# A change to a kernel

A Trainium2 kernel in raw Bass. Each change is traced through the code before it is run; then its result is given, and at the end why.

## The inputs

From the reference program:

~~~python
D_MODEL = 1024
BATCH = 1
SEQ = 256
DEPTH = 2
EPS = 1e-6
A_GROUPS = 4
A_GROUP_DIM = 128
A_CHUNK = 128
A_WIDTH = A_GROUPS * A_GROUP_DIM
B_WINDOWS = (2, 4, 8, 16)
B_GROUPS = 4
B_GROUP_DIM = 128
B_WIDTH = B_GROUPS * B_GROUP_DIM
C_HEADS = 8
C_HEAD = 64
C_WIDTH = C_HEADS * C_HEAD
C_DECAY_LORA = 64
C_AAA_LORA = 64
C_GATE_LORA = 128
C_LORA = C_DECAY_LORA + C_AAA_LORA + C_GATE_LORA
C_PROJ = 3 * C_WIDTH + C_LORA
C_GN_EPS = 64e-5
D_HEADS = 8
D_HEAD = 64
D_WIDTH = D_HEADS * D_HEAD
D_GROUPS = 2
D_STATE = 128
D_CONV = 4
D_CHUNK = 128
D_CONV_DIM = D_WIDTH + 2 * D_GROUPS * D_STATE
N_BRANCH = 4
BRANCH_WIDTH = 512
IN_SPLITS = (2 * A_WIDTH, B_WIDTH, C_PROJ, D_WIDTH, D_CONV_DIM, D_HEADS, N_BRANCH * D_MODEL)
IN_DIM = sum(IN_SPLITS)
D_FF = 3584
N_EXPERTS = 8
TOP_K = 2
N_DENSE = (DEPTH + 1) // 2
N_MOE = DEPTH // 2
kernel_name = 'hybrid_gated_4mixer_moe_trunk'
F32 = jnp.float32
~~~

The reference program's inputs, by name, type and shape:

~~~text
x: float32 [1, 256, 1024]
norm_mix_g: float32 [2, 1024]
w_in: float32 [2, 1024, 8968]
a_ln_g: float32 [2, 512]
a_ln_b: float32 [2, 512]
a_w_s: float32 [2, 4, 128, 128]
a_b_s: float32 [2, 4, 128]
b_w_pool: float32 [2, 4, 128, 128]
b_scale: float32 [2, 512]
c_mix: float32 [2, 1792]
c_w0: float32 [2, 512]
c_w2: float32 [2, 64, 512]
c_a0: float32 [2, 512]
c_a2: float32 [2, 64, 512]
c_g2: float32 [2, 128, 512]
c_k_k: float32 [2, 512]
c_k_a: float32 [2, 512]
c_r_k: float32 [2, 8, 64]
c_ln_g: float32 [2, 512]
c_ln_b: float32 [2, 512]
d_conv_w: float32 [2, 4, 1024]
d_conv_b: float32 [2, 1024]
d_dt_bias: float32 [2, 8]
d_a_log: float32 [2, 8]
d_skip: float32 [2, 8]
d_norm_g: float32 [2, 512]
w_branch: float32 [2, 4, 512, 1024]
w_out: float32 [2, 1024, 1024]
norm_ffn_g: float32 [2, 1024]
ffn_w_gate: float32 [1, 1024, 3584]
ffn_w_up: float32 [1, 1024, 3584]
ffn_w_down: float32 [1, 3584, 1024]
moe_router: float32 [1, 1024, 8]
moe_w_gate: float32 [1, 8, 1024, 3584]
moe_w_up: float32 [1, 8, 1024, 3584]
moe_w_down: float32 [1, 8, 3584, 1024]
norm_final_g: float32 [1024]
~~~

## The kernel

This version passes the check below. Parts that the changes do not touch are left out, as marked.

~~~python
from contextlib import ExitStack
import concourse.bass as bass
from concourse import mybir
F32 = mybir.dt.float32
F32R = mybir.dt.float32r
ALU = mybir.AluOpType
ACT = mybir.ActivationFunctionType
AX_X = mybir.AxisListType.X
P = 128
T = 256
D = 1024
DT = D // P
L = 2
NCH = T // P
# ... lines 15 to 17 left out
H = 8
# ... lines 19 to 28 left out
FLOOR = 1e-24
# ... lines 30 to 33 left out
N_SLOTS = 5
HALF = 1024
MERGE_ORDER = [0, 1, 3, 2]
# ... lines 37 to 49 stand in the diff
N_GU = FT
N_DOWN = DT * FT // BLK
# ... lines 52 to 69 left out
CC, _n = {}, 0
for _name, _k in CC_LIST:
    CC[_name] = _n
    _n += _k
NCC = _n
# ... lines 75 to 81 left out
NSW = _n
NREP = 3 * 512
# ... lines 84 to 93 stand in the diff
    for _v in range(LEVELS):
        _b = _r0 + 6 * _v
        if _v:
            M_USES += [(f"z0{_v - 1}{_c}", (_b - 2) % 4), (f"z1{_v - 1}{_c}", (_b - 1) % 4)]
        M_USES += [(f"t0{_v}{_c}", _b % 4), (f"t1{_v}{_c}", (_b + 1) % 4)]
        _n = "x" if _v < LEVELS - 1 else "z"
        M_USES += [(f"{_n}0{_v}{_c}", (_b + 2) % 4), (f"{_n}1{_v}{_c}", (_b + 3) % 4)]
# ... lines 101 to 107 stand in the diff
    G_USES += [(("gate", _s, 0), 0), (("gate", _s, 1), 1), (("pj", _s, 0), 2), (("pj", _s, 1), 3)]
G_USES += [(("gate", 6, 0), 0), (("gate", 6, 1), 1), (("gate", 7, 0), 2), (("gate", 7, 1), 3),
# ... lines 110 to 113 left out
    for stage, bank in uses:
        total[bank] += 1
        assert stage not in plan
# ... lines 117 to 119 left out
SIDE_AT, _n = {}, 0
for _name, _k in SIDE:
    SIDE_AT[_name] = (_n, _n + _k)
    _n += _k
SIDE_END = _n
G_PLAN, G_TOTAL = bank_plan(G_USES)
def trunk(nc, x_in, stream, pp_in, cc_in, sw_in, rep_in, out):
    with ExitStack() as ctx:
        def sb(name, shape):
            return ctx.enter_context(nc.sbuf_tensor(name, shape, F32))
        def sem(name):
            return ctx.enter_context(nc.semaphore(name))
        x = sb("x", [P, DT, T])
        h_at = -(-nc.sbuf_base // 32) * 32
        h = sb("h", [P, DT, T])
        h_high = ctx.enter_context(nc.sbuf_tensor("h_high", [P, DT, T], F32R))
        ring_at = -(-nc.sbuf_base // 32) * 32
# ... lines 137 to 142 stand in the diff
        rstd = sb("rstd", [P, T])
        rms = sb("rms", [P, T])
        small = sb("small", [P, 256])
        arena_at = -(-nc.sbuf_base // 32) * 32
        arena = sb("arena", [P, 31336])
        def part(name, at, shape):
# ... lines 149 to 154 left out
        def tiles(at, n, w=T):
            return area(at, n * w).rearrange("p (n t) -> p n t", n=n)
# ... lines 157 to 162 left out
        def along(ap, w):
            return ap.unsqueeze(2).to_broadcast([ap.shape[0], ap.shape[1], w])
        ident, ones, heads = const("ident"), const("ones"), const("heads")
# ... lines 166 to 195 left out
        nb = tiles(15976, 4)
        ka = tiles(17000, 4)
# ... lines 198 to 205 left out
        tt = tiles(9744, H, P)
        bv = tiles(10792, 4)
        gg = tiles(11816, 4)
        oo = tiles(6144, 4)
        dif = tiles(20072, CT)
        w_log, c_sum, aa, kk = (tiles(20072 + i * 1024, 4) for i in range(4))
# ... lines 212 to 217 stand in the diff
        mg = [tiles(12840, 2), tiles(13352, 2), h[:, 4:6, :], h[:, 6:8, :]]
        mg_low = [part("mg_low0", 12840, [2, T]), part("mg_low1", 13352, [2, T])]
        mg_low += [nc.alloc_sbuf_tensor_at(f"mg_low{i}", [P, 2, T], F32R, offset=h_at + 4 * 512 * i) for i in (2, 3)]
        mg_high = part("mg_high", 15976, [DT, T])
        def sg_of(step, i):
            return area(4096 + 512 * i, 512) if step == STEPS - 1 else sg[:, i, :]
# ... lines 224 to 268 left out
        v_seq = sem("v_seq")
# ... lines 270 to 272 left out
        S = {n: sem(n) for n in (
            "conv_done conv_silu dt_raw dt_exp cs_ready seg_ready seg_exp "
            "mt_ready d_endraw d_endexp xde_ready er_ready csc_ready yd_ready ydsq "
            "v_stats v_std vn_ready wm_ready ya_ready pooled zc_mixed lora_ready "
# ... lines 277 to 283 stand in the diff
            eng.wait_ge(m_filled[bank], l * M_TOTAL[bank] + n)
        def m_free(eng, l, stage):
            bank, n = M_PLAN[stage]
            if l * M_TOTAL[bank] + n > 1:
                eng.wait_ge(m_drained[bank], l * M_TOTAL[bank] + n - 1)
        def m_done(eng, l, stage):
            bank, n = M_PLAN[stage]
            eng.wait_ge(m_drained[bank], l * M_TOTAL[bank] + n)
# ... lines 292 to 298 left out
        def mb(stage):
            return mbank[M_PLAN[stage][0]]
# ... lines 301 to 334 left out
            def add(self, ins, s):
                ins.then_inc(s, 1)
                self.n[id(s)] = self.n.get(id(s), 0) + 1
            def step(self, ins, s=None):
                s = s or self.own
                self.add(ins, s)
                self.eng.wait_ge(s, self.n[id(s)])
        block = ctx.enter_context(nc.Block())
        @block.sync
        def _(sp):
            first = CC["ident"]
            sp.dma_start(x[:, :, :], x_in).then_inc(x_loaded, 16)
            sp.dma_start(cc[:, 0:first], cc_in[:, 0:first]).then_inc(consts_in, 16)
            sp.dma_start(pp[:, :, :], pp_in).then_inc(consts_in, 16)
            for s in range(RING):
                sp.dma_start(ring[:, s, :], stream[s]).then_inc(landed[s], 16)
                if s == 1:
                    sp.dma_start(sw[:, :], sw_in[0]).then_inc(layer_in, 16)
                    sp.dma_start(cc[:, first:N_KEPT], cc_in[:, first:N_KEPT]).then_inc(all_consts_in, 16)
                    counts = cc_in[:, CC["count"]:CC["count"] + 4 * T].rearrange("p (g t) -> p g t", g=4)
                    sp.dma_start(early[:, :, :], counts[:, :, 0:EARLY]).then_inc(all_consts_in, 16)
                    sp.dma_start(rep[:, :], rep_in[0]).then_inc(layer_in, 16)
# ... lines 357 to 373 left out
        def _(pe):
            pe.wait_ge(consts_in, 32)
            def mm(o, a, b, start=True, stop=True):
                return pe.matmul(o, a, b, start=start, stop=stop, skip_group_check=True)
# ... lines 378 to 384 left out
            def fill(l, stage, last):
                last.then_inc(m_filled[M_PLAN[stage][0]], 1)
            def feature_sum(l, stage, mat, src, n, scale=1):
                m_free(pe, l, stage)
                for j in range(n):
                    last = mm(mb(stage)[:, 0:T], mat, src[:, j, :], j == 0, j == n - 1)
                fill(l, stage, last)
            def two_banks(l, name, lhs, rhs):
                for i in range(2):
                    m_free(pe, l, f"{name}{i}")
# ... lines 395 to 400 stand in the diff
                    last = pe.transpose(mb(stage)[:, i * P:(i + 1) * P], src, ident)
                fill(l, stage, last)
            def project(l, lo, hi):
                for n in range(lo, hi):
# ... lines 405 to 423 left out
                    else:
                        g_free(pe, l, (name, i))
                        for j in range(2):
                            for k in range(DT):
                                if n == 0 and j == 0 and k % 2 == 0:
                                    pe.wait_ge(S["h_split"], 8 * l + k // 2 + 1)
# ... lines 430 to 515 left out
            def mixer_c(l):
                def side(point):
                    merge_quarters(l, *SIDE_AT[point])
# ... lines 519 to 522 left out
                two_banks(l, "cw", lambda j: w2[:, j * P:(j + 1) * P], lambda j: zc[0:64, 12, 1:T + 1])
                two_banks(l, "ca", lambda j: a2[:, j * P:(j + 1) * P], lambda j: zc[64:P, 12, 1:T + 1])
# ... lines 525 to 536 stand in the diff
                turn(l, "nt", [nb[:, j, 0:P] for j in range(4)])
                for c in range(NCH):
# ... lines 539 to 624 left out
                    if c == 0:
# ... lines 626 to 628 left out
                        for hd in range(H):
                            o = mb("S")[half(hd), (hd // 2) * 64:(hd // 2 + 1) * 64]
                            mm(o, kbt[:, 0, hd * 64:(hd + 1) * 64], cv[:, 0, hd * 64:(hd + 1) * 64], True, False)
                            last = mm(o, kbt[:, 1, hd * 64:(hd + 1) * 64], ub[:, hd * 64:(hd + 1) * 64], False, True)
                        fill(l, "S", last)
                side("mu")
                m_done(pe, l, "O1")
# ... lines 636 to 642 stand in the diff
                return half_slot(l, m, b), half_ring(ring_low, l, m, b)
            def merge_quarters(l, lo, hi):
                for n in range(lo, hi):
                    (step, unit), part = MERGE_CHUNKS[n // 4], n % 4
                    half, quarter = part // 2, part % 2
# ... lines 648 to 654 left out
                    else:
                        branch = MERGE_ORDER[step // 2]
                        if part == 0:
                            pe.wait_ge(S["y_low_ready"], 2 * (4 * l + step // 2 + 1))
# ... lines 659 to 665 left out
            def merge(l):
                merge_quarters(l, SIDE_END, 12 * STEPS)
                for i, b in ((0, 0), (1, 0), (0, 1), (1, 1), (2, 0), (2, 1), (3, 0), (3, 1)):
# ... lines 669 to 671 left out
                    for j in range(2):
                        for k in range(4):
                            kt = 4 * b + k
                            if i == 0 and j == 0 and k % 2 == 0:
                                pe.wait_ge(S["mg_low_ready"], 4 * l + kt // 2 + 1)
# ... lines 677 to 686 left out
            def ffn_split():
                low = [ring_low[:, i, :].rearrange("p (b m) -> p b m", b=BLK) for i in range(RING)]
                high = [w_high[:, i, :].rearrange("p (b m) -> p b m", b=BLK) for i in range(2)]
                for s in range(FT):
# ... lines 691 to 693 left out
                    for j in range(2):
                        for k in range(DT):
                            if s == 0 and j == 0 and k % 2 == 0:
                                pe.wait_ge(S["h_split"], 4 + k // 2 + 1)
# ... lines 698 to 750 left out
            def experts():
# ... lines 752 to 754 left out
                with pe.Fori(0, E) as e:
                    groups = e * GROUPS
                    for n in range(N_FFN):
# ... lines 758 to 765 left out
                        for k in range(4):
                            if n < N_GU:
                                bank = gbank[2 * (n // 4 % 2) + n % 4 // 2]
                                kt = 4 * (n % 2) + k
                                last = three(bank[0:CAP, :], hg_high[:, kt, :], hg_low[:, kt, :], wh[:, k, :], wl[:, k, :],
                                             kt == 0, kt == DT - 1)
                            else:
                                kt = 2 * (n - N_GU) + k // 2
# ... lines 774 to 872 left out
        def _(act):
# ... lines 874 to 877 left out
            gn_eps = cc[:, CC["gn_eps"]:CC["gn_eps"] + 1]
            def drain(l, stage, ins):
                q.add(ins, m_drained[M_PLAN[stage][0]])
# ... lines 881 to 887 left out
            def evacuate(l, units):
                for unit in units:
                    name, i = unit
                    act.wait_ge(chunks_used, unit_chunk(l, unit) + 1)
                    src = gb(unit)[:, :]
# ... lines 893 to 912 left out
            def mixer_d(l):
# ... lines 914 to 918 left out
                drain(l, "bt", A(btok[:, :, :], mb("bt")[:, 0:T].rearrange("p (g n) -> p g n", g=2), ACT.Copy))
# ... lines 920 to 928 left out
                drain(l, "st", A(st[:, :, :], mb("st")[:, :].rearrange("p (g n) -> p g n", g=2), ACT.Copy))
# ... lines 930 to 936 left out
                drain(l, "dn", A(rms[:, :], mb("dn")[:, 0:T], ACT.Sqrt, scale=1.0 / 512, bias=eps))
# ... lines 938 to 940 left out
            def mixer_b(l):
                for i in range(2):
                    filled(act, l, f"b{i}")
                    for j in range(2):
                        ins = A(yB[:, 2 * i + j, :], mb(f"b{i}")[:, j * T:(j + 1) * T], ACT.Copy, scale=par(l, "b_scale", 2 * i + j))
                        (q.add(ins, a_seq) if j == 0 else drain(l, f"b{i}", ins))
            def mixer_c(l):
                def side(first, last=None):
                    gates(l, SIDE_AT[first][0], SIDE_AT[last or first][1])
# ... lines 950 to 957 left out
                for name, dst, bias in (("cw", w_log, "w0"), ("ca", aa, "a0")):
                    for i in range(2):
                        filled(act, l, f"{name}{i}")
                        for j in range(2):
                            ins = A(dst[:, 2 * i + j, :], mb(f"{name}{i}")[:, j * T:(j + 1) * T], ACT.Sigmoid,
                                    bias=par(l, bias, 2 * i + j))
                            (q.add(ins, a_seq) if j == 0 else drain(l, f"{name}{i}", ins))
                for i in range(2):
# ... lines 966 to 988 stand in the diff
                        if v:
                            side(f"t{v}{c}")
                        for g in range(2):
                            st_ = f"z{g}{v - 1}{c}" if v else f"zi{g}{c}"
                            filled(act, l, st_)
                            drain(l, st_, A(zz[:, 4 * g:4 * g + 4, :], mb(st_)[:, :].rearrange("p (i t) -> p i t", i=4), ACT.Copy))
# ... lines 995 to 997 left out
                    if c == 0:
                        act.wait_ge(S["ab_ready"], l + 1)
                    else:
                        filled(act, l, "S")
                    for i in range(2):
                        drain(l, f"W{i}{c}", A(wb[:, i * T:(i + 1) * T], mb(f"W{i}{c}")[:, 0:T], ACT.Copy))
                    side(f"U{c}")
                    filled(act, l, f"U{c}")
                    drain(l, f"U{c}", A(ub, mb(f"U{c}")[:, :], ACT.Copy))
                    side(f"O{c}")
                    filled(act, l, f"O{c}")
                    drain(l, f"O{c}", A(oo[:, :, c * P:(c + 1) * P], mb(f"O{c}")[:, :].rearrange("p (j t) -> p j t", j=4), ACT.Copy))
                side("mu")
# ... lines 1011 to 1020 stand in the diff
                    m, b = n // 2, n % 2
                    c = chunk0(l) + NZ + m
                    act.wait_ge(landed[c % RING], 16 * (c // RING + 1))
                    half_free(act, l, m, b)
                    A(half_slot(l, m, b), half_ring(ring, l, m, b), ACT.Copy).then_inc(z_high_ready, 1)
                    highs[0] += 1
            highs = [0]
            def y_split(l, branch):
                for i in range(2):
# ... lines 1030 to 1032 left out
                    A(y_high[:, two, :], (yA, yB, yC, yD)[branch][:, two, :], ACT.Copy).then_inc(S["y_high_ready"], 1)
            def gates(l, lo, hi):
# ... lines 1035 to 1041 stand in the diff
                    n = 2 * step + i
                    unit = ("gate", step, i)
                    act.wait_ge(chunks_used, unit_chunk(l, unit) + 1)
                    if step < STEPS - 1 and 2 * STEPS * l + n > 1:
                        act.wait_ge(merged, 2 * STEPS * l + n - 1)
# ... lines 1047 to 1061 left out
            def split_h(n):
                for i in range(4):
                    act.wait_ge(h_ready, DT * n + 2 * i + 2)
                    A(h_high[:, 2 * i:2 * i + 2, :], h[:, 2 * i:2 * i + 2, :], ACT.Copy).then_inc(S["h_split_high"], 1)
# ... lines 1066 to 1079 left out
            def gathered():
                for i in range(2):
                    A(hg_high[:, 4 * i:4 * i + 4, :], mbank[i][:, 0:4 * CAP].rearrange("p (j s) -> p j s", j=4), ACT.Copy)\
                        .then_inc(S["hg_high_ready"], 1)
            def output():
                for i in range(2):
                    A(ytok[:, i * 512:(i + 1) * 512], mbank[2 + i][0:CAP, :], ACT.Copy).then_inc(S["y_ready"], 1)
            def experts():
                act.wait_ge(S["hg_filled"], 2)
                gathered()
                with act.Fori(0, E) as e:
                    groups = e * GROUPS
                    for n in range(N_FFN):
# ... lines 1093 to 1096 left out
                        if n == 2:
                            act.wait_ge(chunks_used, e * N_FFN + MOE0)
                            act.wait_ge(S["back_filled"], e * 4)
                            act.wait_ge(S["zeroed"], 2)
                            output()
                        if n % 4 == 0 and 4 <= n <= N_GU:
                            g = n // 4 - 1
                            act.wait_ge(chunks_used, e * N_FFN + (MOE0 + n - 2))
                            A(sil_tok[:, g % 2, :], gbank[2 * (g % 2)][0:CAP, :], ACT.Silu).then_inc(S["silu_tok"], 1)
                        if n >= 9 and (n - 9) % 4 == 0 and n <= 33:
                            g = (n - 9) // 4
                            act.wait_ge(S["hid_turned"], groups + (g + 1))
                            A(eu_high[:, 4 * g:4 * g + 4, :], mbank[g % 2][:, 0:4 * CAP].rearrange("p (j s) -> p j s", j=4), ACT.Copy)\
                                .then_inc(S["eu_high_ready"], 1)
                        if n == 39:
                            act.wait_ge(S["hg_filled"], e * 2 + 4)
                            gathered()
                act.wait_ge(chunks_used, N_CHUNKS)
                act.wait_ge(S["back_filled"], 4 * E)
# ... lines 1116 to 1121 left out
            for l in range(L):
                if l == 0:
                    act.wait_ge(x_loaded, 16)
                norm(lambda i: act.wait_ge(ffn_drained, FT + i + 1) if l else None, lambda: filled(act, l, "norm1"),
                     lambda ins: drain(l, "norm1", ins), lambda: (z_high(l, 0), z_high(l, 1)))
# ... lines 1127 to 1132 left out
                    evacuate(l, Z_UNITS[n:n + 1])
                mixer_d_dt(l)
# ... lines 1135 to 1140 stand in the diff
                    m_done(act, l, "S")
# ... lines 1142 to 1149 stand in the diff
                if l == 0:
                    act.dma_start(rep[:, :], rep_in[1]).then_inc(layer_in, 16)
                    act.wait_ge(chunks_used, unit_chunk(l, ("pj", 7, 0)) + 1)
                    high(0)
                norm(lambda i: act.wait_ge(x_mixed, N_OUT * l + i + 1), lambda: filled(act, l, "norm2"), lambda ins: drain(l, "norm2", ins),
# ... lines 1155 to 1177 left out
        def _(pool):
# ... lines 1179 to 1181 left out
            for l in range(L):
# ... lines 1183 to 1202 left out
                for n in range(4, 12):
                    pool.wait_ge(S["gated"], 8 * l + n - 3)
                    pool.wait_ge(merged, 2 * STEPS * l + n)
                    G.tensor_tensor(mg[n % 4], sg_of(n // 2, n % 2).rearrange("p (j t) -> p j t", j=2), mg[n % 4], ALU.add).then_inc(merged, 1)
        @block.vector
        def _(dve):
# ... lines 1209 to 1211 left out
            def marker():
                return V.tensor_copy(small[:, 60:61], small[:, 61:62])
            q.step(V.memset(small[:, 60:62], 0.0))
            dve.wait_ge(consts_in, 32)
            def drain(stage, ins):
                q.add(ins, m_drained[M_PLAN[stage][0]])
# ... lines 1218 to 1235 left out
            def mixer_d_conv(l):
                for i in range(4):
                    g_done(dve, l, ("xbc", i))
                for k in range(4):
                    z_low(l, 8 + k)
                    for j in range(8):
# ... lines 1242 to 1244 left out
                        else:
                            ins = V.scalar_tensor_tensor(conv[:, j, :], xbc[:, j, k:k + T], w, conv[:, j, :], ALU.mult, ALU.add)
# ... lines 1247 to 1252 left out
            def mixer_d(l):
# ... lines 1254 to 1297 left out
                for c in range(NCH):
                    filled(dve, l, f"yd{c}")
                    for j in range(4):
                        ins = V.scalar_tensor_tensor(yD[:, j, c * P:(c + 1) * P], conv[:, j, c * P:(c + 1) * P], par(l, "skip", j),
                                                     mb(f"yd{c}")[:, j * P:(j + 1) * P], ALU.mult, ALU.add)
                        (q.add(ins, v_seq) if j < 3 else drain(f"yd{c}", ins))
                m_done(dve, l, "yd1")
                m_done(dve, l, "yd0")
                dve.wait_ge(v_seq, q.n[id(v_seq)])
# ... lines 1307 to 1312 left out
                for j in range(4):
                    ins = V.scalar_tensor_tensor(yD[:, j, :], yD[:, j, :], par(l, "norm_d", j), rstd[:, :], ALU.mult, ALU.mult)
# ... lines 1315 to 1332 left out
            def mixer_a_out(l):
                for i in range(2):
                    g_done(dve, l, ("u", i))
                for c in range(NCH):
                    filled(dve, l, f"a{c}")
                    y = yA[:, :, c * P:(c + 1) * P]
                    drain(f"a{c}", TT(y, mb(f"a{c}")[:, :].rearrange("p (g t) -> p g t", g=4),
                                      rep[:, 1024:1536].rearrange("p (g t) -> p g t", g=4), ALU.add))
                    m_done(dve, l, f"a{c}")
                    q.step(TT(y, y, u[:, :, c * P:(c + 1) * P], ALU.mult), S["ya_ready"])
# ... lines 1343 to 1350 stand in the diff
                now = zc[:, :, 1:T + 1]
                q.step(TT(dif[:, :, :], zc[:, :, 0:T], now, ALU.subtract))
                for j in range(CT):
                    ins = V.scalar_tensor_tensor(zc[:, j, 1:T + 1], dif[:, j, :], par(l, "mix", j), zc[:, j, 1:T + 1], ALU.mult, ALU.add)
                    (q.add(ins, v_seq) if j < CT - 1 else q.step(ins, S["zc_mixed"]))
                dve.wait_ge(v_seq, q.n[id(v_seq)])
# ... lines 1357 to 1360 left out
                dve.wait_ge(v_seq, q.n[id(v_seq)])
# ... lines 1362 to 1366 left out
                dve.wait_ge(S["reset_ready"], l + 1)
                flat = lambda ap: ap.rearrange("p j t -> p (j t)")
                q.step(V.tensor_tensor_scan(flat(c_sum), reset, flat(w_log), 0.0, ALU.mult, ALU.add))
                by_chunk = lambda ap: flat(ap).rearrange("p (n t) -> p n t", t=P)
# ... lines 1371 to 1376 left out
                m_done(dve, l, "ca0")
                m_done(dve, l, "ca1")
                for j in range(4):
                    q.add(V.tensor_scalar(k2[:, j, :], aa[:, j, :], -1.0, par(l, "k_a", j), ALU.add, ALU.mult), v_seq)
                dve.wait_ge(v_seq, q.n[id(v_seq)])
# ... lines 1382 to 1395 stand in the diff
                    if j < 3:
                        q.add(ins, v_seq)
# ... lines 1398 to 1424 stand in the diff
                        four = slice(4 * g, 4 * g + 4)
                        filled(dve, l, f"n{g}{c}")
                        if c and g == 0:
                            filled(dve, l, "O0")
                        drain(f"n{g}{c}", TT(xx[:, four, :], mb(f"n{g}{c}")[:, :].rearrange("p (i t) -> p i t", i=4), over(const("low2"), 4), ALU.mult))
# ... lines 1430 to 1432 left out
                    for slot in S_ORDER:
                        st_ = f"s{slot}{c}"
                        filled(dve, l, st_)
                        drain(st_, TT(sc[:, slot, :, :].rearrange("p (b a) t -> p b (a t)", b=2), mb(st_)[:, :].rearrange("p (b f) -> p b f", b=2), over(mask, 2), ALU.mult))
# ... lines 1437 to 1439 left out
                    for lv in range(LEVELS):
                        off = cc[:, CC["off"] + lv * P:CC["off"] + (lv + 1) * P]
                        for g in range(2):
                            four = slice(4 * g, 4 * g + 4)
                            filled(dve, l, f"t{g}{lv}{c}")
                            src = mb(f"t{g}{lv}{c}")[:, :].rearrange("p (i t) -> p i t", i=4)
                            drain(f"t{g}{lv}{c}", TT(tt[:, four, :], src, over(off, 4), ALU.mult))
# ... lines 1447 to 1449 left out
                        for g in range(2):
# ... lines 1451 to 1457 left out
                            drain(st_, TT(to[:, four, :], mb(st_)[:, :].rearrange("p (i t) -> p i t", i=4), to[:, four, :], ALU.add))
# ... lines 1459 to 1461 left out
                    if c == 0:
                        filled(dve, l, "S")
                        drain("S", TT(s0[:, :, :], mb("S")[:, 0:256].rearrange("p (j f) -> p j f", j=4), along(small[:, 28:32], 64), ALU.mult))
# ... lines 1465 to 1469 left out
                for i in range(2):
                    filled(dve, l, f"mu{i}")
                filled(dve, l, "mu1")
                for i in range(2):
                    o2 = oo[:, 2 * i:2 * i + 2, :].rearrange("p j t -> p (j t)")
# ... lines 1475 to 1488 stand in the diff
                for i in range(2):
                    m_done(dve, l, f"bo{i}")
                    m_done(dve, l, f"cg{i}")
                z_lows(l, 44)
                q.step(TT(oo[:, :, :], oo[:, :, :], bv[:, :, :], ALU.add))
                for i in range(2):
# ... lines 1495 to 1501 stand in the diff
                    m, b = n // 2, n % 2
                    lows[0] += 1
                    dve.wait_ge(z_high_ready, lows[0])
                    TT(half_ring(ring_low, l, m, b), half_ring(ring, l, m, b), half_slot(l, m, b), ALU.subtract).then_inc(z_low_ready, 1)
            lows = [0]
            def y_lows(l, branch):
                for i in range(2):
                    dve.wait_ge(S["y_high_ready"], 2 * (4 * l + MERGE_ORDER.index(branch)) + i + 1)
                    two = slice(2 * i, 2 * i + 2)
                    TT(y_low[branch][:, two, :], (yA, yB, yC, yD)[branch][:, two, :], y_high[:, two, :], ALU.subtract).then_inc(S["y_low_ready"], 1)
            def products(l, lo, hi):
                for n in range(2 * STEPS):
# ... lines 1514 to 1519 stand in the diff
                            q.add(TT(mg[n], gb(unit)[:, :].rearrange("p (j t) -> p j t", j=2), sg_of(step, i).rearrange("p (j t) -> p j t", j=2),
                                     ALU.mult), g_drained[G_PLAN[unit][0]])
# ... lines 1522 to 1529 stand in the diff
                            dve.wait_ge(merged, 2 * STEPS * l + n)
                            q.add(TT(mg[n % 4], sg_of(step, i).rearrange("p (j t) -> p j t", j=2), mg[n % 4], ALU.add), merged)
                            if i == 1:
                                for p in (n % 4 - 1, n % 4):
# ... lines 1534 to 1540 stand in the diff
                    dve.wait_ge(chunks_used, unit_chunk(l, unit) + 1)
                    x2 = x[:, 2 * i:2 * i + 2, :]
                    q.add(TT(x2, gb(unit)[:, :].rearrange("p (j t) -> p j t", j=2), x2, ALU.add), g_drained[G_PLAN[unit][0]])
                    g_done(dve, l, unit)
                    q.add(marker(), x_mixed)
# ... lines 1546 to 1549 left out
            def split_h(n):
                for i in range(4):
                    dve.wait_ge(S["h_split_high"], 4 * n + i + 1)
                    two = slice(2 * i, 2 * i + 2)
                    TT(h_low[i // 2][:, 2 * (i % 2):2 * (i % 2) + 2, :], h[:, two, :], h_high[:, two, :], ALU.subtract).then_inc(S["h_split"], 1)
# ... lines 1555 to 1558 left out
            def dense():
                for n in range(FT):
# ... lines 1561 to 1564 left out
                    TT(gu_tmp, gbank[n % 4][:, T:2 * T], sil[:, n % 7, :], ALU.mult).then_inc(S["gu_part"], 1)
                    dve.wait_ge(S["gu_part"], n * 2 + 1)
                    V.tensor_copy(gu_high[:, n, :], gu_tmp).then_inc(S["gu_part"], 1)
                    dve.wait_ge(S["gu_part"], n * 2 + 2)
# ... lines 1569 to 1607 left out
            def experts():
# ... lines 1609 to 1613 left out
                with dve.Fori(0, E) as e:
                    groups = e * GROUPS
                    for n in range(N_FFN):
# ... lines 1617 to 1627 left out
                        if n >= 6 and (n - 6) % 4 == 0 and n <= 30:
# ... lines 1629 to 1632 left out
                            TT(hid_tok[:, g % 2, :], gbank[2 * (g % 2) + 1][0:CAP, :], sil_tok[:, g % 2, :], ALU.mult)\
                                .then_inc(S["hid_ready"], 1)
                        if n >= 10 and (n - 10) % 4 == 0 and n <= 34:
                            g = (n - 10) // 4
                            dve.wait_ge(S["eu_high_ready"], groups + (g + 1))
                            TT(eu_low[:, 4 * g:4 * g + 4, :], mbank[g % 2][:, 0:4 * CAP].rearrange("p (j s) -> p j s", j=4),
                               eu_high[:, 4 * g:4 * g + 4, :], ALU.subtract).then_inc(S["eu_ready"], 1)
                        if n == 40:
                            dve.wait_ge(S["hg_high_ready"], e * 2 + 4)
# ... lines 1642 to 1687 left out
            for l in range(L):
                z_low(l, 0)
                norm(lambda: m_done(dve, l, "norm1"), lambda k: par(l, "norm_mix", k), h_ready)
                dve.wait_ge(h_ready, 2 * DT * l + DT)
                split_h(2 * l)
# ... lines 1693 to 1698 stand in the diff
                mixer_a(l)
                mixer_d(l)
# ... lines 1701 to 1710 left out
                else:
# ... lines 1712 to 1714 left out
                    dve.wait_ge(S["back_drained"], 4 * E + 4)
# ... lines 1716 to 1729 left out
def kernel(x, norm_mix_g, w_in, a_ln_g, a_ln_b, a_w_s, a_b_s, b_w_pool, b_scale, c_mix, c_w0, c_w2, c_a0, c_a2, c_g2,
# ... lines 1731 to 1777 left out
    rep = np.zeros((L, P, NREP), np.float32)
# ... lines 1779 to 1799 left out
    cc = np.zeros((P, NCC), np.float32)
# ... lines 1801 to 1814 left out
~~~

## The check

Each version is built for the chip and then run in the instruction-level simulator with its race detector on. The run must end, and the outputs must be finite and agree with the reference within bounds. A version can fail by a data race, a semaphore race, a deadlock, NaN or inf, wrong values, a read of memory that it has not written, or a refusal by the build. The simulator fills memory that was never written with NaN and refuses most reads of bytes that still belong to an earlier tile.

## Change 1, to the kernel above

~~~diff
--- before.py
+++ after.py
@@ -37,13 +37,13 @@
 STEPS = 8
 N_MERGE = 3 * STEPS
 MERGE_CHUNKS = [(_s, _u) for _s in range(STEPS - 2) for _u in range(3)] + [(6, 0), (6, 1), (7, 0), (7, 1), (6, 2), (7, 2)]
-SIDE = [("cw", 8), ("ss", 4), ("bo", 8), ("kt", 8)]
+SIDE = [("cw", 8), ("ss", 4), ("bo", 8), ("sr", 4), ("kt", 4)]
 for _c in range(2):
     SIDE += [(f"s1{_c}", 1), (f"s2{_c}", 1), (f"s3{_c}", 1)]
     for _v in range(6):
         SIDE += [(f"t{_v}{_c}", 1), (f"z{_v}{_c}", 1 + (_v > 1))]
     SIDE += [(f"U{_c}", 1), (f"O{_c}", 1)]
-SIDE += [("mu", 4), ("va", 4)]
+SIDE += [("mu", 4), ("va", 4), ("vr", 4)]
 N_OUT = DT // 2
 N_LATE = N_MERGE + N_OUT
 N_MIX = NZ + N_LATE
@@ -84,10 +84,10 @@
 M_USES = ([("norm1", 0), ("dt", 1), ("cb", 2), ("xt0", 3), ("xt1", 0), ("bt", 1), ("dtT", 2)]
           + [(f"row{i}", (3 + i) % 4) for i in range(4)]
           + [("st", 3), ("yd0", 0), ("yd1", 1), ("a0", 2), ("a1", 3), ("dn", 0), ("b0", 1), ("b1", 2)]
-          + [("cw0", 3), ("cw1", 0), ("ca0", 1), ("ca1", 2), ("cg0", 3), ("cg1", 0), ("ss0", 1), ("ss1", 2),
-             ("bo0", 3), ("bo1", 0), ("vt0", 1), ("vt1", 2), ("kt", 3), ("nt", 0)])
+          + [("cw0", 3), ("cw1", 0), ("ca0", 1), ("ca1", 2), ("cg0", 3), ("cg1", 0), ("ss", 1),
+             ("bo0", 2), ("bo1", 3), ("vt0", 0), ("vt1", 1), ("sr0", 2), ("sr1", 3), ("kt", 0), ("nt", 1)])
 for _c in range(NCH):
-    _r = 2 * _c
+    _r = 2 * _c + 1
     _r0 = _r + 1
     M_USES += [(f"n0{_c}", (_r + 1) % 4), (f"n1{_c}", (_r + 2) % 4)] + [(f"s{_h}{_c}", (_r + 3 + _i) % 4) for _i, _h in enumerate(S_ORDER)]
     M_USES += [(f"zi0{_c}", (_r + 3) % 4), (f"zi1{_c}", _r % 4)]
@@ -101,7 +101,7 @@
     M_USES += [(f"W0{_c}", (_r0 + 2) % 4), (f"W1{_c}", (_r0 + 3) % 4), (f"U{_c}", _r0 % 4), (f"O{_c}", (_r0 + 1) % 4)]
     if _c == 0:
         M_USES += [("S", (_r0 + 2) % 4)]
-M_USES += [("mu0", 1), ("mu1", 2), ("va0", 3), ("va1", 0)]
+M_USES += [("mu0", 2), ("mu1", 3), ("va", 0), ("vr0", 1), ("vr1", 2)]
 M_USES += [("norm2", 0)]
 G_USES = [((u, i), n % 4) for n, (u, i) in enumerate(Z_UNITS)]
 for _s in range(STEPS - 2):
@@ -137,6 +137,7 @@
         ring = sb("ring", [P, RING, CW])
         cc = sb("cc", [P, N_KEPT])
         early = sb("early", [P, 4, EARLY])
+        by_head = sb("by_head", [P, 4, H])
         pp = sb("pp", [P, L, NPP])
         sw = sb("sw", [P, NSW])
         rep = sb("rep", [P, NREP])
@@ -212,6 +213,7 @@
         e_in, e_neg, e_ex = (tiles(7696 + i * 1024, 4) for i in range(3))
         k2 = tiles(10792, 4)
         reset = area(8720, 1024)
+        spread = rep[0:H, 1024:1536]
         tmp1 = tiles(18024, 4)
         tmp2 = tiles(19048, 4)
         sg = rep[:, 0:1024].rearrange("p (b f) -> p b f", b=2)
@@ -277,7 +279,7 @@
             "cum_ready e_ready kr_ready krsq ss_ready ss_sqrt rk_ready ab_ready x_ready "
             "s0_ready cent osq yc_ready gated b_done logits_top probs comb_ready crow_ready "
             "out_ready ffn_x combs_done places rows_done tok_done htok_done flag_ready put_ready back_ready "
-            "reset_ready y_high_ready y_low_ready mg_high_ready mg_low_ready hg_filled hg_high_ready hg_ready silu_tok hid_ready hid_turned eu_high_ready eu_ready y_ready zeroed back_filled back_drained h_split h_split_high gu_part").split()}
+            "by_head_ready spread_ready sr_ready vr_ready reset_ready y_high_ready y_low_ready mg_high_ready mg_low_ready hg_filled hg_high_ready hg_ready silu_tok hid_ready hid_turned eu_high_ready eu_ready y_ready zeroed back_filled back_drained h_split h_split_high gu_part").split()}
         flag = ctx.enter_context(nc.sbuf_tensor("flag", [P, 2], mybir.dt.int32))
         def filled(eng, l, stage):
             bank, n = M_PLAN[stage]
@@ -395,6 +397,13 @@
                     for j in (2 * i, 2 * i + 1):
                         last = mm(mb(f"{name}{i}")[:, (j % 2) * T:(j % 2 + 1) * T], lhs(j), rhs(j))
                     fill(l, f"{name}{i}", last)
+            def head_sums(l, stage, src):
+                m_free(pe, l, stage)
+                for j in range(4):
+                    last = mm(mb(stage)[0:H, 0:T], by_head[:, j, :], src[:, j, :], j == 0, j == 3)
+                fill(l, stage, last)
+            def over_heads(l, name):
+                two_banks(l, name, lambda j: spread[:, j * P:(j + 1) * P], lambda j: rstd[0:H, :])
             def turn(l, stage, parts):
                 m_free(pe, l, stage)
                 for i, src in enumerate(parts):
@@ -525,12 +534,17 @@
                 two_banks(l, "cg", lambda j: sw[:, SW["g2"] + j * P:SW["g2"] + (j + 1) * P], lambda j: zc[:, 13, 1:T + 1])
                 side("ss")
                 pe.wait_ge(S["krsq"], l + 1)
-                two_banks(l, "ss", lambda j: heads, lambda j: tmp1[:, j, :])
+                pe.wait_ge(S["by_head_ready"], 1)
+                head_sums(l, "ss", tmp1)
                 side("bo")
                 pe.wait_ge(S["rk_ready"], l + 1)
                 two_banks(l, "bo", lambda j: heads, lambda j: tmp2[:, j, :])
                 for c in range(NCH):
                     turn(l, f"vt{c}", [zc[:, 8 + j, 1 + c * P:1 + (c + 1) * P] for j in range(4)])
+                side("sr")
+                pe.wait_ge(S["spread_ready"], l + 1)
+                pe.wait_ge(S["sr_ready"], l + 1)
+                over_heads(l, "sr")
                 side("kt")
                 pe.wait_ge(S["ab_ready"], l + 1)
                 turn(l, "kt", [ka[:, j, 0:P] for j in range(4)])
@@ -636,7 +650,10 @@
                 two_banks(l, "mu", lambda j: heads, lambda j: oo[:, j, :])
                 side("va")
                 pe.wait_ge(S["osq"], l + 1)
-                two_banks(l, "va", lambda j: heads, lambda j: tiles(7696, 4)[:, j, :])
+                head_sums(l, "va", tiles(7696, 4))
+                side("vr")
+                pe.wait_ge(S["vr_ready"], l + 1)
+                over_heads(l, "vr")
             ys = [yA, yB, yC, yD]
             def halves(l, m, b):
                 pe.wait_ge(z_low_ready, 2 * (l * N_LATE + m) + b + 1)
@@ -966,23 +983,24 @@
                     filled(act, l, f"cg{i}")
                     drain(l, f"cg{i}", A(gg[:, 2 * i:2 * i + 2, :], mb(f"cg{i}")[:, :].rearrange("p (j t) -> p j t", j=2), ACT.Copy))
                 side("ss")
-                act.wait_ge(S["ss_ready"], l + 1)
-                q.add(A(tmp1[:, :, :], tmp1[:, :, :], ACT.Sqrt), S["ss_sqrt"])
+                filled(act, l, "ss")
+                m_done(act, l, "ss")
+                q.add(A(rstd[0:H, :], rstd[0:H, :], ACT.Sqrt), S["ss_sqrt"])
                 side("bo")
                 act.wait_ge(S["cum_ready"], l + 1)
                 q.add(A(e_in[:, :, :], c_sum[:, :, :], ACT.Exp), S["e_ready"])
                 q.add(A(e_neg[:, :, :], c_sum[:, :, :], ACT.Exp, scale=-1.0), S["e_ready"])
                 q.add(A(e_ex[:, :, :], w_log[:, :, :], ACT.Exp), S["e_ready"])
                 q.add(A(small[:, 28:32], small[:, 28:32], ACT.Exp), S["e_ready"])
-                act.wait_ge(S["ab_ready"], l + 1)
-                m_done(act, l, "bo1")
                 for c in range(NCH):
                     filled(act, l, f"vt{c}")
                     drain(l, f"vt{c}", A(cv[:, c, :], mb(f"vt{c}")[:, :], ACT.Copy))
-                side("kt")
+                side("sr")
+                z_highs(l, SIDE_AT["kt"][0] // 2 + N_SLOTS)
                 for i, name in enumerate(("kt", "nt")):
                     filled(act, l, name)
                     drain(l, name, A(kbt[:, i, :], mb(name)[:, :], ACT.Copy))
+                side("kt")
                 for c in range(NCH):
                     side(f"s1{c}", f"s3{c}")
                     for v in range(LEVELS):
@@ -1011,10 +1029,9 @@
                 act.wait_ge(S["cent"], 2 * (l + 1))
                 q.add(A(tiles(7696, 4)[:, :, :], oo[:, :, :], ACT.Square), S["osq"])
                 side("va")
-                for i in range(2):
-                    filled(act, l, f"va{i}")
-                    drain(l, f"va{i}", A(tiles(8720, 4)[:, 2 * i:2 * i + 2, :], mb(f"va{i}")[:, :].rearrange("p (j t) -> p j t", j=2),
-                                         ACT.Sqrt, scale=1.0 / 64, bias=gn_eps))
+                filled(act, l, "va")
+                drain(l, "va", A(rstd[0:H, :], mb("va")[0:H, 0:T], ACT.Sqrt, scale=1.0 / 64, bias=gn_eps[0:H]))
+                side("vr")
             def z_highs(l, upto):
                 while highs[0] < 2 * l * N_LATE + min(upto, 2 * N_LATE):
                     n = highs[0] - 2 * l * N_LATE
@@ -1035,7 +1052,7 @@
                 for q4 in range(lo, hi):
                     (step, i), part = MERGE_CHUNKS[q4 // 4], q4 % 4
                     z_highs(l, q4 // 2 + N_SLOTS)
-                    if (step, i) == (6, 2) and part == 0:
+                    if (step, i) == (7, 1) and part == 3:
                         y_split(l, 2)
                     if part < 3 or i == 2:
                         continue
@@ -1135,6 +1152,7 @@
                 evacuate(l, Z_UNITS[10:12])
                 mixer_d(l)
                 mixer_b(l)
+                z_highs(l, N_SLOTS)
                 evacuate(l, Z_UNITS[18:])
                 mixer_c(l)
                 if l == 0:
@@ -1142,8 +1160,9 @@
                     act.wait_ge(S["ya_ready"], NCH)
                     act.dma_start(sw[:, :], sw_in[1]).then_inc(layer_in, 16)
                 gates(l, SIDE_END, 12 * STEPS)
-                z_highs(l, 2 * N_MERGE + N_SLOTS)
                 for i in range(4):
+                    if i == 2:
+                        z_highs(l, 2 * N_MERGE + N_SLOTS)
                     act.wait_ge(merged, 2 * STEPS * l + 13 + i)
                     A(mg_high[:, 2 * i:2 * i + 2, :], mg[i], ACT.Copy).then_inc(S["mg_high_ready"], 1)
                 z_highs(l, 2 * N_LATE)
@@ -1343,8 +1362,11 @@
             def mixer_c(l):
                 def side(first, last=None):
                     products(l, SIDE_AT[first][0], SIDE_AT[last or first][1])
+                z_lows(l, N_SLOTS)
                 y_lows(l, 0)
-                z_lows(l, 5)
+                for c in range(NCH):
+                    m_done(dve, l, f"a{c}")
+                q.step(V.tensor_copy(spread.rearrange("p (h m) -> p h m", h=H), along(ident[0:H, 0:H], 64)), S["spread_ready"])
                 for i in range(CT // 2):
                     g_done(dve, l, ("c", i))
                 dve.wait_ge(S["pooled"], l + 1)
@@ -1382,14 +1404,8 @@
                 for j in range(4):
                     q.add(V.scalar_tensor_tensor(k2[:, j, :], k2[:, j, :], 1.0, k[:, j, :], ALU.add, ALU.mult), v_seq)
                 dve.wait_ge(v_seq, q.n[id(v_seq)])
-                for i in range(2):
-                    filled(dve, l, f"ss{i}")
-                filled(dve, l, "ss1")
-                for i in range(2):
-                    drain(f"ss{i}", V.tensor_scalar(tmp1[:, 2 * i:2 * i + 2, :], mb(f"ss{i}")[:, :].rearrange("p (j t) -> p j t", j=2),
-                                                    FLOOR, None, ALU.max))
-                for i in range(2):
-                    m_done(dve, l, f"ss{i}")
+                filled(dve, l, "ss")
+                drain("ss", V.tensor_scalar(rstd[0:H, :], mb("ss")[0:H, 0:T], FLOOR, None, ALU.max))
                 z_lows(l, 10)
                 for j in range(4):
                     ins = V.scalar_tensor_tensor(tmp2[:, j, :], r[:, j, :], par(l, "r_k", j), k2[:, j, :], ALU.mult, ALU.mult)
@@ -1398,27 +1414,31 @@
                     else:
                         q.step(ins, S["rk_ready"])
                 dve.wait_ge(v_seq, q.n[id(v_seq)])
-                q.step(marker(), S["ss_ready"])
                 side("ss", "bo")
+                dve.wait_ge(S["ss_sqrt"], l + 1)
+                q.step(V.reciprocal(rstd[0:H, :], rstd[0:H, :]), S["sr_ready"])
                 z_lows(l, 12)
-                dve.wait_ge(S["ss_sqrt"], l + 1)
-                q.step(V.reciprocal(tmp1[:, :, :], tmp1[:, :, :]))
-                z_lows(l, 14)
-                q.step(TT(kk[:, :, :], kk[:, :, :], tmp1[:, :, :], ALU.mult))
                 dve.wait_ge(S["e_ready"], 4 * (l + 1))
                 arj = ar.rearrange("p j c a t -> p (j c) a t")
-                q.add(TT(arj[:, :, 0, :], by_chunk(kk), by_chunk(e_ex), ALU.mult), v_seq)
                 rc = r.rearrange("p j (c t) -> p j c t", c=NCH)
                 q.add(TT(ar[:, :, :, 1, :], rc, e_in.rearrange("p j (c t) -> p j c t", c=NCH), ALU.mult), v_seq)
-                q.add(TT(ka[:, :, :], k2[:, :, :], e_neg[:, :, :], ALU.mult), v_seq)
-                q.step(V.scalar_tensor_tensor(flat(aa), flat(kk), -1.0, flat(aa), ALU.mult, ALU.mult))
-                q.step(TT(nb[:, :, :], aa[:, :, :], e_neg[:, :, :], ALU.mult), S["ab_ready"])
+                q.step(TT(ka[:, :, :], k2[:, :, :], e_neg[:, :, :], ALU.mult))
+                z_lows(l, 14)
                 for i in range(2):
                     filled(dve, l, f"bo{i}")
                     drain(f"bo{i}", TT(bv[:, 2 * i:2 * i + 2, :], mb(f"bo{i}")[:, :].rearrange("p (j t) -> p j t", j=2),
                                        v[:, 2 * i:2 * i + 2, :], ALU.mult))
+                for i in range(2):
+                    filled(dve, l, f"sr{i}")
+                    drain(f"sr{i}", TT(kk[:, 2 * i:2 * i + 2, :], mb(f"sr{i}")[:, :].rearrange("p (j t) -> p j t", j=2),
+                                       kk[:, 2 * i:2 * i + 2, :], ALU.mult))
+                for i in range(2):
+                    m_done(dve, l, f"sr{i}")
+                q.add(TT(arj[:, :, 0, :], by_chunk(kk), by_chunk(e_ex), ALU.mult), v_seq)
+                q.step(V.scalar_tensor_tensor(flat(aa), flat(kk), -1.0, flat(aa), ALU.mult, ALU.mult))
+                q.step(TT(nb[:, :, :], aa[:, :, :], e_neg[:, :, :], ALU.mult), S["ab_ready"])
                 z_lows(l, 16)
-                side("kt")
+                side("sr", "kt")
                 mask = cc[:, CC["strict_up"]:CC["strict_up"] + 2 * P]
                 for c in range(NCH):
                     for g in range(2):
@@ -1475,14 +1495,18 @@
                     drain(f"mu{i}", V.scalar_tensor_tensor(o2, mb(f"mu{i}")[:, :], -1.0 / 64, o2, ALU.mult, ALU.add))
                     m_done(dve, l, f"mu{i}")
                     q.add(marker(), S["cent"])
-                z_lows(l, SIDE_AT["va"][1] // 2 + 3)
+                z_lows(l, SIDE_AT["va"][1] // 2 + 2)
                 side("mu", "va")
-                m_done(dve, l, "va0")
-                m_done(dve, l, "va1")
-                va = tiles(8720, 4)
-                q.step(V.reciprocal(va[:, :, :], va[:, :, :]))
-                z_lows(l, SIDE_END // 2 + 5)
-                q.step(TT(oo[:, :, :], oo[:, :, :], va[:, :, :], ALU.mult))
+                m_done(dve, l, "va")
+                q.step(V.reciprocal(rstd[0:H, :], rstd[0:H, :]), S["vr_ready"])
+                side("vr")
+                z_lows(l, SIDE_END // 2 + 3)
+                for i in range(2):
+                    filled(dve, l, f"vr{i}")
+                    drain(f"vr{i}", TT(oo[:, 2 * i:2 * i + 2, :], mb(f"vr{i}")[:, :].rearrange("p (j t) -> p j t", j=2),
+                                       oo[:, 2 * i:2 * i + 2, :], ALU.mult))
+                for i in range(2):
+                    m_done(dve, l, f"vr{i}")
                 for j in range(4):
                     q.add(V.tensor_scalar(oo[:, j, :], oo[:, j, :], par(l, "ln_g", j), par(l, "ln_b", j), ALU.mult, ALU.add), v_seq)
                 dve.wait_ge(v_seq, q.n[id(v_seq)])
@@ -1495,7 +1519,7 @@
                     two = slice(2 * i, 2 * i + 2)
                     q.add(TT(yC[:, two, :], oo[:, two, :], gg[:, two, :], ALU.mult), S["yc_ready"])
                 y_lows(l, 2)
-                z_lows(l, 46)
+                z_lows(l, 48)
             def z_lows(l, upto):
                 while lows[0] < 2 * l * N_LATE + min(upto, 2 * N_LATE):
                     n = lows[0] - 2 * l * N_LATE
@@ -1514,6 +1538,8 @@
                     step, i = n // 2, n % 2
                     if lo < 4 * MERGE_CHUNKS.index((step, 2)) + 4 <= hi:
                         unit = ("pj", step, i)
+                        if n in (12, 14):
+                            z_lows(l, n + 38)
                         dve.wait_ge(chunks_used, unit_chunk(l, unit) + 1)
                         g_done(dve, l, ("gate", step, i))
                         if n < 4:
@@ -1522,8 +1548,6 @@
                         else:
                             q.add(TT(sg_of(step, i), gb(unit)[:, :], sg_of(step, i), ALU.mult), g_drained[G_PLAN[unit][0]])
                         g_done(dve, l, unit)
-                        if n in (12, 14):
-                            z_lows(l, 48 + (n - 12))
                         if n < 12:
                             q.add(marker(), merged if n < 4 else S["gated"])
                         else:
@@ -1534,7 +1558,7 @@
                                     dve.wait_ge(S["mg_high_ready"], 4 * l + p + 1)
                                     TT(mg_low[p][:, :, :], mg[p], mg_high[:, 2 * p:2 * p + 2, :], ALU.subtract).then_inc(S["mg_low_ready"], 1)
             def merge(l):
-                products(l, SIDE_AT["va"][1], 12 * STEPS)
+                products(l, SIDE_END, 12 * STEPS)
                 z_lows(l, 2 * N_LATE)
                 for i in range(N_OUT):
                     unit = ("out", i)
@@ -1693,6 +1717,11 @@
                 for n in range(1, 8):
                     z_low(l, n)
                 dve.wait_ge(all_consts_in, 32)
+                if l == 0:
+                    q.step(V.memset(by_head[:, :, :], 0.0))
+                    for j in range(4):
+                        ins = V.tensor_copy(by_head[:, j, 2 * j:2 * j + 2], cc[:, CC["heads"]:CC["heads"] + P:64])
+                        (q.step(ins, S["by_head_ready"]) if j == 3 else q.add(ins, v_seq))
                 mixer_d_dt(l)
                 mixer_d_conv(l)
                 mixer_d_decay(l)
~~~

### Trace

**Step 1. Inventory.**
- `SIDE`: `kt` 8 becomes `sr` 4 plus `kt` 4; `vr` 4 is added.
- `M_USES`: `ss0/ss1` become `ss`, `va0/va1` become `va`; `sr0/1` and `vr0/1` are new; banks rotate, `_r = 2*_c + 1`.
- New buffer `by_head` [128,4,8]; new view `spread = rep[0:H,1024:1536]`; semaphores `by_head_ready spread_ready sr_ready vr_ready` (`spread_ready` to `vr_ready` count per layer).
- PE: `head_sums`, `over_heads`, new `ss`, `sr`, `va`, `vr`.
- ACT: `Sqrt` on `rstd[0:H]`; waits on `ab_ready` and `bo1` before `vt` removed; `side("kt")` after the kt/nt drains; `va` into `rstd`; `y_split(l,2)` at (7,1) part 3; early `z_highs(l,N_SLOTS)`; a late `z_highs` moved into the `mg_high` loop.
- DVE: writes `spread` and `by_head`; clamps into `rstd`; reciprocal; kk scaled from PSUM; bo drains earlier; `z_lows` limits change.

**Step 2. SIDE arithmetic.** cw 0-8, ss 8-12, bo 12-20, sr 20-24, kt 24-28. Each chunk has 3+6+10+2 = 21 points, so the loops cover 28-70. Then mu 70-74, va 74-78, vr 78-82. `SIDE_END` is 82 of 96. PE, ACT and DVE take ranges from `SIDE_AT`, and `products` in `merge` now starts at `SIDE_END`, so no quarter is lost.

**Step 3. Bank rotation.** PE order is ss 1, bo 2,3, vt 0,1, sr 2,3, kt 0, nt 1, then with `_r`=1: n0 2, n1 3. For `_c`=1, r0=4: U 0, O 1, then mu 2,3, va 0, vr 1,2, norm2 0. Per-bank plan order equals PE emission order. Bank 1: ca0 (ACT), ss (DVE), vt1 (ACT), nt (ACT). Before vt1, `m_free` waits for the ss drain, so neither a PSUM bank conflict nor an unordered drain count appears there.

**Step 4. Are the new operands legal and right?** `by_head[:, j, :]` is [128,8] and `src[:, j, :]` [128,256], giving [8,256] accumulated over four j. The copy takes columns 0 and 64 of `heads` into columns 2j, 2j+1, the two halves of tile j. Expansion: `spread[:, j*P:(j+1)*P]` [8,128] with `rstd[0:H,:]` [8,256] gives [128,256], in a half bank. `along(ident[0:H,0:H],64)` is [8,8,64], matching the rearranged output. All start at partition 0. The DVE products take one PSUM input and one SBUF input, within the PSUM page's limit in the Trainium skill.

**Step 5. Who writes these before PE reads?** `by_head` is zeroed with `q.step`, then copied after `all_consts_in` reaches 32; PE has `pe.wait_ge(S["by_head_ready"], 1)`. Copies j=0..2 signal `v_seq` and j=3 signals `by_head_ready`, on one DVE queue; the skill calls VectorE strict FIFO. This is also how `zc_mixed` is published. `spread` follows both `m_done(a{c})`, so the bias in those columns has already been read; `spread_ready` counts l+1. The layer-1 reload of `rep` by ACT comes after `y_split(l,2)`; its own waits are left out, but `y_high_ready` and `yc` lie downstream of vr. In printed lines PE's vr reads end before `filled(dve, l, "vr0")`, then `yc_ready`, then `mg`, whose `merged` ACT awaits ahead of any new load.

**Step 6. Does `rstd` have a second owner?** Clamp (DVE) increments `m_drained` for ss; ACT does `m_done(act, l, "ss")`, then Sqrt, `ss_sqrt`; DVE waits, takes the reciprocal, `sr_ready`; PE reads; DVE sees `filled sr`. The next write is ACT's `va` drain, after va was filled, which follows sr in PE order, `osq` from ACT and `cent` from DVE. Then DVE `m_done va`, reciprocal, `vr_ready`, PE. Norm2 comes later than vr. Each link has a wait.

**Step 7. Aliasing of `bv` and `k2`.** Both are `tiles(10792, 4)`. The bo drains now write `bv` before `ab_ready`. The reader of `k2` is `q.step(TT(ka..., k2...))`, which waits for its own completion first; tmp2's products finished before. kk is multiplied in place and `m_done sr0/1` precedes the reads for `arj` and `aa`. Values keep the same formula: kk over sqrt(max(sum, FLOOR)).

**Step 8. Can the sr section deadlock?** PE bo quarters 12-19 need ten lows: `z_lows(l, 10)` precedes `rk_ready`. ACT in bo reaches highs 9+5=14, so lows 12 and 14 can be met. PE sr quarters 20-23 need twelve lows: `z_lows(l, 12)` stands before the e_ready wait. PE's `over_heads` needs bo0/bo1 drained; DVE drains bo before waiting for sr. ACT sr reaches 16 at q4=22, then 12+5=17, whose slot depends on half 11, quarters 22-23, not on ab. PE kt 24-27 needs fourteen lows, supplied before bo. ACT then awaits kt; gate (2,0) at q4=27 waits `merged` 16l+3, and DVE's `side("sr","kt")` supplies step 1, whose gates ACT issued earlier, in bo. No cycle.

**Step 9. The mu, va, vr tail.** DVE `z_lows` to 78//2+2 = 41; ACT at q4=72 gives 36+5 = 41 before osq. PE vr quarters 78-81 need 41 lows, met. DVE then asks 82//2+3 = 44; ACT at q4=78 gives 44. ACT gate (6,1) waits for `merged` 16l+12, filled from step 5 at index 72, in DVE's mu/va products.

**Step 10. The end of the merge.** ACT at q4=86 reaches 48, then at 87 runs `y_split(l, 2)`; DVE's `y_lows(l, 2)` and `z_lows(l, 48)` follow `yc_ready`. Half 47 needs half 42, quarters 84-85, with 44 lows given. For n=12 DVE wants 50 (ACT q4=90), half 44 being consumed after y_low C. For n=14 it wants 52 (q4=94). ACT's request for 53 now lies after i=1 of the `mg_high` loop, while DVE needs no more than 52 before n=15. These counts agree.

**Step 11. Removed ACT waits before vt.** Does `cv` lie on bytes DVE still uses before `ab_ready`? The definition of `cv` is left out. tmp1, an operand whose last DVE read fell before the old `ab_ready`, is no longer read by DVE after krsq, and PE's read precedes vt. v's chunk 1 cannot share bytes with `cv[:, 0, :]`, because PE still transposes it for vt1 while vt0 is drained. The rest of v, r, aa and kk are read later by DVE, and no printed line excludes them. kbt keeps its order: kt is filled only after `ab_ready`, now after bo.

**Step 12. The early `z_highs(l, 5)`.** It stands before `evacuate(l, Z_UNITS[18:])`, and needs chunks NZ..NZ+2 landed and slots free. `half_free`, RING and PE's project ranges are left out. DVE's `z_lows(l, N_SLOTS)` now precedes `y_lows(l, 0)`, matching ACT's earlier highs.

**Step 13. Weighing.** No printed line shows a failure. `by_head` adds 128 bytes per partition; the total cannot be formed. The riskiest access is ACT's drain of vt into `cv` without `ab_ready`; what supports it is the removal of DVE's read of tmp1, though the address is unseen. A race there is the leading alternative, then a deadlock at the early highs. The forecast is a pass.

Verdict before the run: it passes the check (chance of passing: 70 in 100).

### Result

The version passed the check. It also gave the right result on a Trainium2 chip.

## Why change 1 passed

A near version deadlocked:

~~~text
DeadlockException: Deadlock detected!
simulate(): machine quiescent with 42 timeline(s) still parked — deadlock:
  core 0 I-10451: parked on SemWait { wait: SyncWait { sync_type: semaphore, id: 124, ant_name: Some("merged"), wait_mode: sem_ge_imm, wait_value: Some(11), wait_reg: None }, receive_overhead_ns: 8 }
  core 0 I-11634: parked on SemWait { wait: SyncWait { sync_type: semaphore, id: 175, ant_name: Some("gated"), wait_mode: sem_ge_imm, wait_value: Some(7), wait_reg: None }, receive_overhead_ns: 8 }
[cut]
~~~

From that version to this one:

~~~diff
--- before.py
+++ after.py
@@ -1497,7 +1497,8 @@
                     q.add(marker(), S["cent"])
                 z_lows(l, SIDE_AT["va"][1] // 2 + 2)
+                side("mu", "va")
                 m_done(dve, l, "va")
                 q.step(V.reciprocal(rstd[0:H, :], rstd[0:H, :]), S["vr_ready"])
-                side("mu", "vr")
+                side("vr")
                 z_lows(l, SIDE_END // 2 + 3)
                 for i in range(2):
~~~

The most breakable place is the mu/va/vr tail, where DVE, ACT and Pool wait on one another. Here `side("mu", "va")` stands before `m_done(dve, l, "va")`. Its range is 70-78, and `(5,2)` ends at 4·17+4 = 72, so DVE issues step 5's products (n = 10, 11) before waiting for ACT's `va` drain.

The near version put `m_done(dve, l, "va")` and the reciprocal first and called `side("mu", "vr")` afterwards. ACT must pass `side("va")` (quarters 74-77) before it drains `va`. At quarter 75 it meets gate (6,0), n = 12, which in layer 0 waits for `merged` 12-1 = 11. Pool supplies that increment at n = 10, after `gated` 10-3 = 7. The seventh `gated` increment is step 5's first product, which DVE had not issued because it stood at `m_done`.

The message's `merged` 11 and `gated` 7 fit these two waits; they are likely ACT's and Pool's, since it names no engine. DVE's wait is not among the printed lines; that it stood at `m_done` follows from the code. The rule comes from the code: DVE must issue the product before it waits on an engine that needs it ahead of the awaited drain. In the passing version, `side("vr")` (78-82) holds no product for DVE, because `(6,2)` ends only at 92.

The trace in hindsight. The forecast was right. Step 9 came nearest: it placed step 5 in "DVE's mu/va products", but followed only gate (6,1) and `merged` 16l+12. Quarter 79 holds that gate, in `vr`. The tighter wait is gate (6,0) at quarter 75, for 16l+11, which ACT meets before the `va` drain; the step also did not set DVE's products against `m_done(dve, l, "va")`. No step's conclusion is shown false. One sentence of step 5 is loose: only vr0's reads end before `filled(dve, l, "vr0")`; PE issues vr1's matmuls after that fill, and the same DVE loop waits for `vr1` before `yc_ready`, so the ordering holds. Steps 11 and 12 rested on left-out lines (`cv`'s address, `half_free`), and step 13 named both as open doubts. The simulator pass settles them for the checker, with no race or deadlock found; the chip run shows one right result.

To carry over. When a section splits side work between engines around a drain, list which products the draining engine's gates ahead of that drain wait for, with their counts, and check that the waiting engine issues those products before its wait on that drain.
